# A change to a kernel

A Trainium2 kernel in raw Bass. Each change is traced through the code before it is run; then its result is given, and at the end why.

## The inputs

From the reference program:

~~~python
D_MODEL = 1024
BATCH = 1
SEQ = 2048
DEPTH = 1
PLE_DIM = 256
HEAD_DIM = 64
DIFF_HEADS = 4
DIFF_QK = 2 * HEAD_DIM
DIFF_V = 2 * HEAD_DIM
DIFF_WIDTH = DIFF_HEADS * DIFF_V
DIL_HEADS = 8
DIL_WIDTH = DIL_HEADS * HEAD_DIM
DIL_PATTERNS = ((128, 1), (512, 4), (2048, 16))
MIX_WIDTH = DIFF_WIDTH + DIL_WIDTH
Q_BLOCK = 128
NORM_EPS = 1e-6
MASK_VALUE = -1e30
IN_SPLIT_SIZES = (
    DIFF_HEADS * DIFF_QK,
    DIFF_HEADS * DIFF_QK,
    DIFF_WIDTH,
    DIL_WIDTH,
    DIL_WIDTH,
    DIL_WIDTH,
    MIX_WIDTH,
)
IN_WIDTH = sum(IN_SPLIT_SIZES)
IN_SPLIT_IDX = tuple(int(v) for v in np.cumsum(IN_SPLIT_SIZES)[:-1])
N_MIXERS = 4
EPS = 1e-6
NEG = -1e30
BIG = 1e30
T5_BUCKETS = 32
T5_MAX_DIST = 128
ATTN_HEADS = 16
HEAD_DIM_2 = D_MODEL // ATTN_HEADS
KV_HEADS = 4
GQA = ATTN_HEADS // KV_HEADS
SWA_WINDOW = 128
RWKV_HEAD = 64
RWKV_HEADS = D_MODEL // RWKV_HEAD
RWKV_LORA_W = 64
RWKV_LORA_A = 64
RWKV_GN_EPS = 64e-5
NSA_CMP_LEN = 32
NSA_CMP_STRIDE = 16
LRU_C = 8.0
def setup_inputs(seed=0):
    out = dict(first_inputs(seed))
    for name, value in second_inputs(seed + 1).items():
        if name != "x":
            out[name + "_2"] = value
    return out
def setup_inputs(seed=0):
    import zlib
    import numpy as np
    out = dict(_drawn_inputs(seed))
    spreads = {}
    factors = {'mix_norm_g': 4.568,
     'diff_q_norm_g': 8.0,
     'diff_k_norm_g': 8.0,
     'lambda_q1': 7.343,
     'lambda_k2': 8.0,
     'diff_sub_norm_g': 8.0,
     'dil_q_norm_g': 8.0,
     'dil_k_norm_g': 8.0,
     'ple_norm_g': 200.0,
     'norm_g_2': 6.755,
     'a_sinks_2': 64.0}
    for name, (base, spread) in spreads.items():
        noise = np.random.default_rng([zlib.crc32(name.encode()), seed]).standard_normal(out[name].shape)
        drawn = base * np.exp(spread * noise) if base else spread * noise
        out[name] = __import__('jax').numpy.asarray(drawn.astype(out[name].dtype))
    for name, factor in factors.items():
        out[name] = (out[name] * factor).astype(out[name].dtype)
    return out
~~~

## The kernel

This version passes the check below. Parts that the changes do not touch are left out, as marked.

~~~python
import math
from contextlib import ExitStack
import numpy as np
import concourse.bass as bass
from concourse import mybir
ALU = mybir.AluOpType
ACT = mybir.ActivationFunctionType
F32 = mybir.dt.float32
F32R = mybir.dt.float32r
BF16 = mybir.dt.bfloat16
AX_X = mybir.AxisListType.X
P = 128
S = 2048
D = 1024
KT = D // P
NT = S // P
HD = 64
BANK = 512
# ... lines 19 to 22 left out
Q_HEADS = 16
KV_HEADS = 4
GROUP = Q_HEADS // KV_HEADS
WIN = 2 * P
BUCKETS = 32
SPREAD = 3 * P
class Phase:
    def __init__(self, nc, name):
        self.nc, self.name, self.stack, self.counters = nc, name, ExitStack(), []
    def __enter__(self):
        return self
    def __exit__(self, *e):
        return self.stack.__exit__(*e)
    def sb(self, name, shape, dt=F32):
        return self.stack.enter_context(self.nc.sbuf_tensor(f"{self.name}_{name}", shape, dt))
    def banks(self, name, n):
        return self.stack.enter_context(self.nc.psum_tensor(f"{self.name}_{name}", [P, n, BANK], F32))
    def sem(self, name):
        self.counters.append(self.stack.enter_context(self.nc.semaphore(f"{self.name}_{name}")))
        return self.counters[-1]
    def sems(self, name, n):
        return [self.sem(f"{name}{i}") for i in range(n)]
    def block(self):
        self.stack.callback(self.clear)
        return self.stack.enter_context(self.nc.Block())
    def clear(self):
        nums = sorted(counter.num for counter in self.counters)
        first = nums[0]
        for num, following in zip(nums, nums[1:] + [None]):
            if following != num + 1:
                self.nc.gpsimd.sem_clear(range(first, num + 1))
                first = following
def column(v):
    return v.rearrange("(n one) -> n one", one=1)
def row_on_all(v, n):
    return v.partition_broadcast(n)
# ... lines 59 to 62 left out
    carry = ph.sb("carry", [P, KT, D])
# ... lines 64 to 68 left out
        block = ph.block()
# ... lines 70 to 84 left out
class InOutputs:
    def __init__(self, cols, rows, z1):
        self.cols = cols
        self.rows_v = rows.rearrange("(quarter t p) (ct n) -> ct quarter p t n", t=4, p=P, n=P)
        self.z_v = z1.rearrange("t p ct n -> ct p t n")
# ... lines 90 to 102 left out
class SwaOutputs:
    def __init__(self, q2, k2, v2, z2):
        self.q_v = q2.rearrange("t (part e) h n -> part h e t n", part=2)
        self.k_v = k2.rearrange("t e part h n -> part h e t n")
        self.v_v = v2.rearrange("(quarter t p) (ct n) -> ct quarter p t n", t=4, p=P, n=P)
        self.z_v = z2.rearrange("t (half e) ct n -> ct half e t n", half=2)
    def stores(self, kind):
        return 4 if kind in ("split_scaled", "split") else 2 if kind == "silu_cols" else 1
    def store(self, sp, kind, col, k, stage, arrived):
        ct, tiles = k // 4, slice(4 * (k % 4), 4 * (k % 4) + 4)
        if kind == "rows":
            sp.dma_start(self.v_v[ct][k % 4], stage.rearrange("p (t n) -> p t n", n=P)).then_inc(arrived, 16)
        else:
            for part in range(2):
                side, j, half = place_of(2 * (2 * (col - 6) + ct) + part)
                sp.dma_start(self.z_v[4 * side + j][half][:, tiles],
                             stage[part * HD:(part + 1) * HD].rearrange("p (t n) -> p t n", n=P)).then_inc(arrived, 16)
    def store_part(self, eng, kind, col, k, part, stage, arrived):
        ct, tiles = k // 4, slice(4 * (k % 4), 4 * (k % 4) + 4)
        view, first = (self.q_v, 2 * (2 * col + ct)) if kind == "split_scaled" else (self.k_v, 2 * ct)
        for half in range(2):
            eng.dma_start(view[part][first + half][:, tiles],
                          stage[half * HD:(half + 1) * HD].rearrange("p (t n) -> p t n", n=P)).then_inc(arrived, 16)
# ... lines 126 to 129 left out
SWA_PAIRS = [((6, "silu_cols"), (7, "silu_cols")), ((4, "split"), (0, "split_scaled")),
# ... lines 131 to 133 left out
FORMS = 7
QUAD_OUT = 4
class StrassenInputs:
    def __init__(self, ph, lasting, x, w, pairs, carry):
        self.pairs = pairs
        self.x_t = x.rearrange("(t p) n -> t p n", p=P)
        self.w_b = w.rearrange("(kt p) (b n) -> b p kt n", p=P, n=BLK)
        self.w_raw = carry[:, 0:4].rearrange("p (j a) (b n) -> p j (a b) n", j=2, n=BLK)
        self.x_first = carry[:, 4:8]
        self.x_second = ph.sb("x_second", [P, 4, D])
        self.gain_t = ph.sb("gain_t", [P, KT])
        self.inv = ph.sb("inv", [P, NT])
        self.half_down = ph.sb("half_down", [P, 1])
        self.x_loaded = ph.sems("x_loaded", 8)
        self.w_loaded = ph.sems("w_loaded", 4)
        self.x_later_loaded = lasting.sems(ph.name + "_x_later_loaded", 8)
        self.w_later_loaded = lasting.sems(ph.name + "_w_later_loaded", 4)
        self.gain_t_loaded = ph.sem("gain_t_loaded")
# ... lines 152 to 165 left out
    def load_w(self, sp, pair, n):
        arrived = (self.w_later_loaded if pair else self.w_loaded)[n]
        k_half, c_half = slice(4 * (n % 2), 4 * (n % 2) + 4), slice((n // 2) * P, (n // 2 + 1) * P)
        for j in range(2):
            block = self.pairs[pair % len(self.pairs)][j][0]
            sp.dma_start(self.w_raw[:, j, k_half, c_half], self.w_b[block][:, k_half, c_half]).then_inc(arrived, 16)
    def load_x(self, sp, t):
        sp.dma_start(self.slot(t), self.x_t[t]).then_inc((self.x_loaded if t < 8 else self.x_later_loaded)[t % 8], 16)
# ... lines 174 to 176 left out
def first_projection(nc, c, x, gain, w, outputs, next_loads, lasting, qk):
    PAIRS_IN_ALL = 2 * len(IN_PAIRS)
    PLAIN = 8
    PRODUCTS = PLAIN + FORMS * (PAIRS_IN_ALL - 1)
# ... lines 181 to 226 left out
        at = users.index(final_no(pair_of(n), final_of(n), j))
# ... lines 228 to 270 left out
        form = form_of(n)
        return 14 * (pair_of(n) - 1) + (0, 0, 2, 4, 6, 8, 12)[form] + (2 * j + 1 if form == 5 else j + 1)
    stored = lasting.sems("p_stored", ROOMS)
    with Phase(nc, "p") as ph:
        ident, heads2, eps = c["ident"], c["heads2"], c["eps"]
        inputs = StrassenInputs(ph, ph, x, w, IN_PAIRS, c["carry"])
        inv, half_down, gain_t = inputs.inv, inputs.half_down, inputs.gain_t
        y_hi = ph.sb("y_hi", [P, FORMS, 4, BANK], F32R)
        y_lo = ph.sb("y_lo", [P, FORMS, 4, BANK], F32R)
# ... lines 280 to 287 left out
        stat = ph.sb("stat", [P, NT])
# ... lines 289 to 308 left out
        x_lo_made = ph.sem("x_lo_made")
        acc_full = ph.sem("acc_full")
# ... lines 311 to 323 left out
        block = ph.block()
# ... lines 325 to 793 left out
        def _(pe):
# ... lines 795 to 830 left out
            for n in range(PRODUCTS):
                g, form = pair_of(n), form_of(n)
                for j in range(2):
                    if j == 0:
                        pe.wait_ge(x_lo_made, n + 1)
# ... lines 836 to 855 left out
                    mm.then_inc(acc_full, 1)
# ... lines 857 to 862 left out
            if row_at(PRODUCTS - 1) is not None:
                turn_rows(PRODUCTS - 1, 1)
            if norm_at(PRODUCTS - 1) is not None:
                sum_squares(PRODUCTS - 1)
    return wait_all_stored
class SwaInputs(StrassenInputs):
    READY = 7
    def __init__(self, ph, lasting, x, w, pairs, carry):
        super().__init__(ph, lasting, x, w, pairs, carry)
        self.first_normed = ph.sem("first_normed")
# ... lines 873 to 879 stand in the diff
    RING = 3
    READY = inputs.READY
# ... lines 882 to 890 left out
    def emptied(g, i, j):
        upto = QUAD_OUT * g + i
        return 16 * sum(outputs.stores(kind_of(n // QUAD_OUT, j)) for n in range(upto))
# ... lines 894 to 898 left out
    split_at = {28: 0, 29: 1, 34: 3, 35: 4, 36: 5, 37: 6}
# ... lines 900 to 905 stand in the diff
        return late + early
# ... lines 907 to 911 left out
    def wait_low_room(eng, g, i, j):
        before = QUAD_OUT * g + i
        if before == 0:
            return
        last = (before - 1) // QUAD_OUT, (before - 1) % QUAD_OUT, j
        if kind_of(last[0], j) in SPLITS:
            eng.wait_ge(stored[j], emptied(g, i, j))
        elif kind_of(last[0], j) == "rows":
# ... lines 920 to 924 left out
    stored = lasting.sems("s_stored", 2)
    def wait_stored(eng):
        for j in range(2):
            eng.wait_ge(stored[j], emptied(PAIRS_IN_ALL, 0, j))
# ... lines 929 to 936 stand in the diff
        u_b = ph.sb("u_b", [P, 2, BANK])
        out_hi = ph.sb("out_hi", [P, 2, BANK])
        out_lo = ph.sb("out_lo", [P, 2, BANK])
        t2 = ph.sb("t2", [P, 2, 4, P])
        acc = ph.banks("acc", 4)
        aux = ph.banks("aux", 4)
        rooted = ph.sem("rooted")
# ... lines 944 to 955 left out
        x_lo_made = ph.sem("x_lo_made")
        acc_full = ph.sem("acc_full")
# ... lines 958 to 962 left out
        staged = ph.sems("staged", 2)
        block = ph.block()
# ... lines 965 to 979 left out
        def _(sp):
            def store(g, i):
                c_half, t_half = SIDE_OF_FINAL[i]
                for j in range(2):
# ... lines 984 to 988 left out
                    if kind in SPLITS:
                        outputs.store_part(sp, kind, col, k, 1, out_lo[:, j], stored[j])
                    else:
# ... lines 992 to 1005 stand in the diff
            pool.tensor_scalar(rest, sq_sums[:, READY:NT], 1.0 / D, EPS, ALU.mult, ALU.add).then_inc(rooted, 1)
            pool.wait_ge(rooted, 1)
            pool.tensor_tensor(rest, rest, half_down[:, 0:1].to_broadcast([P, NT - READY]), ALU.pow).then_inc(inverted, 1)
            for n in range(PRODUCTS):
                g, form = n // FORMS, n % FORMS
                if form < 4 and g + 1 < PAIRS_IN_ALL:
                    pool.wait_ge(x_lo_made, FORMS * g + form + 4)
                    inputs.load_w(pool, g + 1, (2, 1, 0, 3)[form])
                if n in x_loads_at:
# ... lines 1015 to 1020 stand in the diff
                g, form = m // FORMS, m % FORMS
# ... lines 1022 to 1026 left out
                if m >= RING:
                    act.wait_ge(acc_full, 2 * (m - RING) + 2)
                act.activation(x_hi[:, m % RING], inputs.place(place), ACT.Copy).then_inc(x_hi_made, 1)
            def make_first_hi(half):
                act.wait_ge(inputs.first_kept, 2 * READY)
                kts = slice(2 * half, 2 * half + 2)
                act.activation(y_at(y_hi, 0, ALL)[:, kts], y_raw(0, ALL)[:, kts], ACT.Copy).then_inc(y_hi_made, 1)
            def scale_rows(t):
                act.wait_ge(inverted, 1)
                inputs.wait_x(act, t)
                act.activation(inputs.slot(t), inputs.slot(t), ACT.Copy, scale=inv[:, t:t + 1]).then_inc(normed, 1)
            def make_t2_hi(half, n):
                act.wait_ge(t2_made, 2 * half + n + 1)
                if half == 1:
                    act.wait_ge(acc_full, 2 * (SECOND - FORMS + 2) + 2)
                act.activation(y_at(y_hi, 2, part_of(half, n)), t2_at(half, n), ACT.Copy).then_inc(y_hi_made, 1)
            def make_y_hi(half, form):
                if half == 1:
                    act.wait_ge(acc_full, 2 * (SECOND - FORMS + form) + 2)
# ... lines 1046 to 1056 left out
                act.activation(y_at(y_hi, form, ALL), y_raw(RAW_OF_FORM[form], ALL), ACT.Copy).then_inc(y_hi_made, 1)
            def keep_p1(g, j):
                act.wait_ge(acc_full, 2 * FORMS * g + j + 1)
                if g >= 1:
                    act.wait_ge(summed, sums(g - 1, 6, j))
                act.activation(u_a[:, j], bank_of(FORMS * g, j), ACT.Copy, scale=scale_of(g, j)).then_inc(p1_kept, 1)
            def finish(g, i, j):
# ... lines 1064 to 1068 left out
                if kind == "silu_cols":
                    act.activation(out_hi[:, j], out_lo[:, j], ACT.Silu).then_inc(staged[j], 1)
# ... lines 1071 to 1075 left out
                else:
                    act.activation(out_hi[:, j].bitcast(F32R), out_lo[:, j], ACT.Copy).then_inc(z_hi_made, 1)
                    c_half, t_half = SIDE_OF_FINAL[i]
                    act.wait_ge(z_hi_made, hi_no[g, i, j])
                    outputs.store_part(act, kind, SWA_PAIRS[g % len(SWA_PAIRS)][j][0],
                                       4 * c_half + 2 * (g // len(SWA_PAIRS)) + t_half, 0, out_hi[:, j], stored[j])
# ... lines 1082 to 1094 left out
            finish(0, 0, 1)
            make_x_hi(3)
# ... lines 1097 to 1102 stand in the diff
                    elif form in FINAL_OF_FORM:
                        finish(g, FINAL_OF_FORM[form], j)
# ... lines 1105 to 1112 left out
                elif n in split_at:
                    make_y_hi(1, split_at[n])
        @block.vector
        def _(dve):
            def make_x_lo(m):
                dve.wait_ge(x_hi_made, m + 1)
                dve.tensor_tensor(x_lo[:, m % RING], inputs.place(PLACE_OF_FORM[m % FORMS]),
                                  x_hi[:, m % RING].bitcast(F32), ALU.subtract).then_inc(x_lo_made, 1)
# ... lines 1121 to 1124 left out
            def sum_s2(g):
                wait_summed(dve, g, 1)
                dve.wait_ge(x_lo_made, FORMS * g + 1)
                dve.tensor_tensor(inputs.place(0), inputs.place(2), inputs.place(0), ALU.subtract).then_inc(x_summed, 1)
            def sum_s4(g):
                wait_summed(dve, g, 2)
                dve.wait_ge(x_lo_made, FORMS * g + 2)
                dve.tensor_tensor(inputs.place(1), inputs.place(1), inputs.place(0), ALU.subtract).then_inc(x_summed, 1)
            def sum_s3(g):
                wait_summed(dve, g, 3)
                dve.wait_ge(x_lo_made, FORMS * g + 3)
                dve.tensor_tensor(inputs.place(0), inputs.place(3), inputs.place(0), ALU.subtract).then_inc(x_summed, 1)
            def make_first_lo(half):
                dve.wait_ge(y_hi_made, half + 1)
                kts = slice(2 * half, 2 * half + 2)
                dve.tensor_tensor(y_at(y_lo, 0, ALL)[:, kts], y_raw(0, ALL)[:, kts],
                                  y_at(y_hi, 0, ALL)[:, kts].bitcast(F32), ALU.subtract).then_inc(y_lo_made, 1)
# ... lines 1142 to 1161 left out
            def sum_t3_t4(half, n):
                part = part_of(half, n)
                dve.wait_ge(t2_made, 2 * half + n + 1)
                dve.wait_ge(y_lo_made, y_need[half][1])
                dve.tensor_tensor(y_raw(0, part), t2_at(half, n), y_raw(0, part), ALU.subtract).then_inc(t3_made, 1)
                dve.tensor_tensor(y_raw(1, part), y_raw(1, part), t2_at(half, n), ALU.subtract).then_inc(t4_made, 1)
            def make_t2_lo(half, n):
                dve.wait_ge(y_hi_made, y_need[half][1] + n + 1)
                part = part_of(half, n)
# ... lines 1171 to 1310 left out
DIL_HEADS = 8
LAM_INIT = 0.2
class DiffInputs:
    QUAD = 4 * P
    QUADS = S // QUAD
    def __init__(self, ph, cols, carry):
        self.cols = cols
        self.k_raw = carry[:, 0:2]
        self.q_raw = carry[:, 2:4].rearrange("p a (b n) -> p a b n", b=2)
        self.k_loaded = ph.sem("diff_k_loaded")
        self.q_loaded = ph.sems("diff_q_loaded", 2)
# ... lines 1322 to 1329 left out
        for half in range(2):
# ... lines 1331 to 1333 left out
    def load_first(self, sp):
        self.load_q(sp, 0)
        self.load_k(sp, 0)
        self.load_q(sp, 1)
class DilatedBias:
# ... lines 1339 to 1341 left out
    def __init__(self, ph, carry):
        self.tables = ph.sb("tables", [P, 2, 4, 2 * P], F32R)
        self.own = ph.sb("own", [P, 2, 4, P], F32R)
        self.slopes = ph.sb("slopes", [P, self.FACTORS, 3 * HD], F32R)
        self.near = ph.sb("near", [P, 2, self.WIDE])
        self.raw = carry[:, 4:8].rearrange("p (a b) n -> p a (b n)", a=2)
        self.counted = ph.sem("counted")
        self.made = ph.sem("made")
        self.raw_loaded = ph.sems("raw_loaded", 2)
    def load_first(self, sp, cols):
        for item in range(2):
            sp.dma_start(self.raw[:, item], cols[(BQ, BK)[item]]).then_inc(self.raw_loaded[item], 16)
# ... lines 1354 to 1360 left out
    def fill(self, pool, ident, piece):
        near, tables, own, slopes = self.near[:, 0], self.tables, self.own, self.slopes
# ... lines 1363 to 1395 left out
def diff_attention(nc, c, inputs, wait_z_stored, lambdas, cols, rows, a_rows, a_sums, a_squares, bias):
    VW = 2 * HD
# ... lines 1398 to 1403 left out
    with Phase(nc, "d") as ph:
        ident = c["ident"]
        k_raw, q_raw, k_loaded, q_loaded = inputs.k_raw, inputs.q_raw, inputs.k_loaded, inputs.q_loaded
# ... lines 1407 to 1413 left out
        w_t = ph.sb("w_t", [P, 2, NT, P])
# ... lines 1415 to 1420 left out
        unused = ph.sb("unused", [P, VW])
        lam_in = ph.sb("lam_in", [P, 4, HD])
        lam = ph.sb("lam", [P, 8])
        score = ph.banks("score", 4)
# ... lines 1425 to 1429 left out
        counted = ph.sem("counted")
# ... lines 1431 to 1453 left out
        block = ph.block()
# ... lines 1455 to 1551 left out
        def _(act):
# ... lines 1553 to 1563 left out
            def exp(m, s):
# ... lines 1565 to 1567 left out
                act.activation(e[:, m % 3, s], e[:, m % 3, s], ACT.Exp, bias=neg_top[:, m % 2, s:s + 1], scale=-1.0,
                               accum_out=sums).then_inc(exped, 1)
# ... lines 1570 to 1750 left out
def dilated_attention(nc, c, cols, rows, o_parts, bias, w_next, a_sums, a_squares, root):
    PAIRS = DIL_HEADS // 2
# ... lines 1753 to 1755 left out
    WIN = 2 * P
# ... lines 1757 to 1761 left out
    SLOTS = 16
# ... lines 1763 to 1783 left out
    with Phase(nc, "l") as ph:
# ... lines 1785 to 1796 left out
        score = ph.banks("score", 4)
# ... lines 1798 to 1817 left out
        block = ph.block()
# ... lines 1819 to 1929 left out
        def _(act):
# ... lines 1931 to 1936 left out
            def exp(u):
# ... lines 1938 to 1941 left out
                for h in range(2):
                    act.activation(e[:, u % 4, h, 0:width(n)], score[:, 2 * (n % 2) + h, scores_of(n, j)], ACT.Exp,
                                   bias=stage[:, u % SLOTS, 2 * HD + h:2 * HD + h + 1],
                                   accum_out=stage[:, u % SLOTS, 2 * HD + 2 + h:2 * HD + 3 + h]).then_inc(exped, 1)
# ... lines 1946 to 2102 left out
class CarriedWeights:
    def __init__(self, ph, name, matrix, carry):
        self.src = matrix.rearrange("(kt p) n -> kt p n", p=P)
        self.raw = carry
        self.loaded = ph.sem(f"{name}_loaded")
    def load(self, sp, kt):
        sp.dma_start(self.raw[:, kt], self.src[kt]).then_inc(self.loaded, 16)
class SplitWeights:
    def __init__(self, ph, carried, extra=None):
        self.carried = carried
        self.hi = ph.sb("w_hi", [P, KT, D], F32R)
        self.lo = ph.sb("w_lo", [P, KT, D], F32R)
        self.hi_made = ph.sem("w_hi_made")
        self.lo_made = ph.sems("w_lo_made", 2)
# ... lines 2117 to 2130 left out
    mm = pe.matmul(out, left[0], right[0], start=first, stop=False)
    mm = pe.matmul(out, left[0], right[1], start=False, stop=False)
    return pe.matmul(out, left[1], right[0], start=False, stop=last)
def merge_and_project(nc, c, x, sub_gain, w_mine, w_next, a_rows, root, o_parts, z1, x2, sq_sums, t5_table, choice,
                      by_distance, tables_out, early):
    PAIRS = DIL_HEADS // 2
# ... lines 2137 to 2141 left out
    AHEAD = 3
    with Phase(nc, "m") as ph:
# ... lines 2144 to 2148 left out
        xt = ph.sb("xt", [P, AHEAD, D])
# ... lines 2150 to 2152 left out
        y_hi = ph.sb("y_hi", [P, 2, KT, P], F32R)
        y_lo = ph.sb("y_lo", [P, 2, KT, P], F32R)
        small = ph.sb("small", [P, 6, 3, DIL_HEADS])
        unused = ph.sb("unused", [P, D])
# ... lines 2157 to 2162 left out
        tables = c["carry"][:, 4:8].rearrange("p a (b n) -> p (a b) n", n=WIN)
# ... lines 2164 to 2168 left out
        z_loaded = ph.sems("z_loaded", AHEAD)
        x_loaded = ph.sems("x_loaded", AHEAD)
        gain_loaded = ph.sem("gain_loaded")
# ... lines 2172 to 2198 left out
        block = ph.block()
        @block.sync
        def _(sp):
# ... lines 2202 to 2211 left out
            def load_x(t):
                sp.dma_start(xt[:, t % AHEAD], x_t[t]).then_inc(x_loaded[t % AHEAD], 16)
# ... lines 2214 to 2400 left out
        def _(pe):
            w_hi, w_lo = w.hi, w.lo
# ... lines 2403 to 2454 left out
class GateInputs:
    AHEAD = 4
    def __init__(self, ph, x2, emb, norm_gain, xt):
        self.x2_t = x2.rearrange("(t p) d -> t p d", p=P)
        self.emb_t = emb.rearrange("(t p) d -> t p d", p=P)
        self.norm_gain = norm_gain
        self.xt = xt
        self.et = ph.sb("et", [P, self.AHEAD, emb.shape[1]])
        self.gain_all = ph.sb("gain_all", [P, D])
        self.x_loaded = ph.sems("x_loaded", self.AHEAD)
        self.gain_loaded = ph.sem("gain_loaded")
# ... lines 2466 to 2471 left out
def gate_and_embed(nc, c, sq_sums, w_mine, emb, w_proj, early, x3, sq_sums3, swa_inputs, swa_gain):
# ... lines 2473 to 2476 left out
    with Phase(nc, "g") as ph:
# ... lines 2478 to 2482 left out
        xt, et, gain_all = early.xt, early.et, early.gain_all
        x_loaded, gain_loaded = early.x_loaded, early.gain_loaded
# ... lines 2485 to 2515 left out
        block = ph.block()
# ... lines 2517 to 2700 left out
PAIRS = Q_HEADS // 2
STEPS = NT * PAIRS
LATE = 22
K_RING = 3
V_RING = 4
# ... lines 2706 to 2715 left out
    last = quarter == 3
    return t, n, quarter, last
def turn_uses():
# ... lines 2719 to 2732 left out
    for u in range(-3, STEPS + LATE):
# ... lines 2734 to 2739 left out
        if side_at(u, 7) is not None:
            by_dve += 1
# ... lines 2742 to 2748 stand in the diff
        self.sink_loaded = ph.sem("sink_loaded")
# ... lines 2750 to 2787 stand in the diff
        e = ph.sb("e", [P, 3, 2, WIN + 2])
        e_t = ph.sb("e_t", [P, E_SLOTS, 2, GROUP, P])
        neg = ph.sb("neg", [P, 3, 2])
        total = ph.sb("total", [P, Q_HEADS])
        inv = ph.sb("inv", [P, 2, 8])
        inv_hi = ph.sb("inv_hi", [P, 8], F32R)
        inv_parts = ph.sb("inv_parts", [P, 2, ROWS])
# ... lines 2795 to 2822 stand in the diff
        turned = ph.sem("turned")
        moved_act = ph.sem("moved_act")
# ... lines 2825 to 2842 left out
        stored = ph.sems("stored", 2)
        block = ph.block()
        move_sem = {"act": moved_act, "dve": moved_dve}
        def first_key(t):
            return P if t == 0 else 0
        def heads_of(s):
            return e_t[:, s // 2 % E_SLOTS, :, 2 * (s % 2):2 * (s % 2) + 2]
        def wait_moved(eng, use):
            who, n = moved[use]
# ... lines 2852 to 2900 stand in the diff
                        sp.wait_ge(stored[t % 2], 16 * (t // 2))
                        load_x(t)
# ... lines 2903 to 2908 left out
        def _(pool):
            def make_y_lo(hh):
                t, at = hh // 2, slice(4 * (hh % 2), 4 * (hh % 2) + 4)
# ... lines 2912 to 2921 stand in the diff
                    pool.wait_ge(inv_turned, m - 1)
                pool.tensor_copy(inv_hi[:, :], inv[:, m % 2]).then_inc(inv_hi_made, 1)
# ... lines 2924 to 2927 left out
            def root(t):
                pool.wait_ge(squared, t + 1)
                pool.tensor_scalar(stat[:, t % 2, 1:2], stat[:, t % 2, 0:1], 1.0 / D, EPS, ALU.mult, ALU.add)\
                    .then_inc(meaned, 1)
                pool.wait_ge(meaned, t + 1)
                pool.tensor_tensor(stat[:, t % 2, 2:3], stat[:, t % 2, 1:2], half_down[:, 0:1], ALU.pow)\
# ... lines 2934 to 2951 left out
            pool.wait_ge(power_set, 1)
# ... lines 2953 to 2960 stand in the diff
                    root((u - 20) // 8)
        @block.scalar
        def _(act):
            def exp(s):
                t, p = s // PAIRS, s % PAIRS
                at = slice(first_key(t), WIN + 1)
# ... lines 2967 to 2969 left out
                if s >= PAIRS:
                    act.wait_ge(inverted, (s - PAIRS) // 4 + 1)
                for j in range(2):
                    act.activation(e[:, s % 3, j, at], e_in[:, 2 * p + j, at], ACT.Exp, bias=neg[:, s % 3, j:j + 1], scale=-1.0,
                                   accum_out=total[:, 2 * p + j:2 * p + j + 1]).then_inc(exped, 1)
            def move(s):
                t = s // PAIRS
                blocks = slice(first_key(t) // P, 2)
                act.wait_ge(turned, s + 1)
                if s // 2 >= E_SLOTS:
# ... lines 2980 to 2988 stand in the diff
                if t >= 2:
                    act.wait_ge(projected, 2 * (t - 1))
                act.activation(y_hi[:, t % 2, at], y[:, at], ACT.Copy).then_inc(y_hi_made, 1)
            def square(t):
# ... lines 2993 to 3014 stand in the diff
            def bias_and_top(s):
                t, p = s // PAIRS, s % PAIRS
                at = slice(first_key(t), WIN)
                if s == 0:
                    dve.wait_ge(tables_loaded, 64)
                dve.wait_ge(scored, s + 1)
                if s >= PAIRS:
                    dve.wait_ge(exped, 2 * (s - PAIRS + 1))
                elif s >= 3:
                    dve.wait_ge(exped, 2 * (s - 2))
                for j in range(2):
                    h = 2 * p + j
                    dve.tensor_tensor_reduce(e_in[:, h, at], score[:, s % 2, j * WIN + at.start:(j + 1) * WIN],
                                             tables[:, h, at], -1.0, less[:, h:h + 1], ALU.add, ALU.min,
# ... lines 3029 to 3043 left out
            def spread_rows(m):
# ... lines 3045 to 3050 left out
                dve.tensor_tensor(inv_rows[0:ROWS, :].rearrange("p (j n) -> p j n", j=GROUP),
# ... lines 3052 to 3054 left out
            def norm(m):
                t, at = m // 2, slice(4 * (m % 2), 4 * (m % 2) + 4)
                dve.wait_ge(inv_spread, m + 1)
                dve.wait_ge(z_loaded[t % 2], 16 * (t // 2 + 1))
                if m >= 1:
                    dve.wait_ge(gated, m)
                dve.tensor_tensor(z_inv[:, :], z[:, t % 2, at].rearrange("p k n -> p (k n)"),
                                  turn[:, use_no[("b", m)] % 2], ALU.mult).then_inc(moved_dve, 1)
                wait_moved(dve, ("b", m))
                dve.wait_ge(valued, m + 1)
                if m >= 2:
                    dve.wait_ge(y_lo_made, m - 1)
                dve.tensor_tensor(y[:, at].rearrange("p k n -> p (k n)"), out[:, m % 2], z_inv[:, :], ALU.mult)                   .then_inc(gated, 1)
            def add(t, n):
                at = slice(n * BANK, (n + 1) * BANK)
# ... lines 3070 to 3072 left out
                dve.tensor_tensor(xt[:, t % 2, at], acc[:, n], xt[:, t % 2, at], ALU.add).then_inc(added, 1)
            def scale(t):
                dve.wait_ge(rooted, t + 1)
                if t == 0:
                    dve.wait_ge(gain_loaded, 16)
                dve.scalar_tensor_tensor(out=xt[:, t % 2], in0=xt[:, t % 2], scalar=stat[:, t % 2, 2:3],
                                         in1=gain_all, op0=ALU.mult, op1=ALU.mult).then_inc(scaled, 1)
# ... lines 3080 to 3082 left out
            dve.tensor_copy(e_in[:, :, WIN:WIN + 1], less[:, :].unsqueeze(2)).then_inc(sink_set, 1)
# ... lines 3084 to 3098 left out
                    scale((u - 21) // 8)
        @block.tensor
# ... lines 3101 to 3109 stand in the diff
                if s >= 2:
                    pe.wait_ge(biased, 2 * (s - 1))
                now, old = t % K_RING, (t - 1) % K_RING
# ... lines 3113 to 3119 stand in the diff
                t = s // PAIRS
                use = use_no[("e", s)]
# ... lines 3122 to 3124 left out
                for j in range(2):
                    for n in range(first_key(t) // P, 2):
# ... lines 3127 to 3129 left out
            def values(m):
                t, side = m // 2, m % 2
                if side == 0:
                    pe.wait_ge(v_loaded[t % V_RING], 16 * (t // V_RING + 1))
# ... lines 3134 to 3156 left out
            def project(t, n, quarter, last):
                if t == 0 and n == 0:
                    pe.wait_ge(w_lo_made, 2 * quarter + 2)
# ... lines 3160 to 3184 left out
def build(nc, a, choice, result):
    def scratch(name, *shape):
        return nc.dram_tensor(name, shape, F32, kind="Internal").ap()
# ... lines 3188 to 3191 left out
    x2, x3 = scratch("x2", S, D), scratch("x3", S, D)
    q2, k2 = scratch("q2", NT, P, Q_HEADS, P), scratch("k2", NT, HD, 2, KV_HEADS, P)
    v2, z2 = scratch("v2", S, KV_HEADS * HD), scratch("z2", NT, P, KT, P)
    by_distance = scratch("by_distance", Q_HEADS, SPREAD)
    tables = scratch("tables", P, Q_HEADS, WIN)
    with Phase(nc, "k") as ph:
# ... lines 3198 to 3201 left out
        window_inputs = WindowInputs(ph, tables, a["a_w_out_2"], a["a_sinks_2"], c["carry"])
# ... lines 3203 to 3206 left out
        sq_sums = ph.sb("sq_sums", [P, NT])
# ... lines 3208 to 3210 left out
        sq_sums3 = ph.sb("sq_sums3", [P, NT])
        with Phase(nc, "b") as held:
            bias = DilatedBias(held, c["carry"])
            diff_attention(nc, c, diff_inputs, wait_z_stored, [a[f"lambda_{n}"] for n in ("q1", "k1", "q2", "k2")], cols, rows, a_rows, a_sums,
                           a_squares, bias)
            dilated_attention(nc, c, cols, rows, o_parts, bias, w_merge, a_sums, a_squares, root)
            held.clear()
        with Phase(nc, "j") as swa_held:
            swa_inputs = SwaInputs(swa_held, ph, x3, a["a_w_in_2"], SWA_PAIRS, c["carry"])
            with Phase(nc, "e") as held:
                early = GateInputs(held, x2, a["p"], a["ple_norm_g"], swa_inputs.x_second)
                merge_and_project(nc, c, a["x"], a["diff_sub_norm_g"], w_merge, w_gate, a_rows, root, o_parts, z1, x2,
                                  sq_sums, a["t5_table_2"], choice, by_distance, tables, early)
# ... lines 3224 to 3233 stand in the diff
    from concourse.bass_utils import run_bass_kernel_spmd as _run
    nc = _bacc.Bacc("TRN2", target_bir_lowering=False, num_devices=1)
# ... lines 3236 to 3245 left out
    result = nc.dram_tensor("result", (1, S, D), F32, kind="ExternalOutput").ap()
    build(nc, args, choice, result[0])
    r = _run(nc, [arrays], core_ids=[0])
    return r.results[0]["result"]
~~~

## The check

Each version is built for the chip and then run in the instruction-level simulator with its race detector on. The run must end, and the outputs must be finite and agree with the reference within bounds. A version can fail by a data race, a semaphore race, a deadlock, NaN or inf, wrong values, a read of memory that it has not written, or a refusal by the build. The simulator fills memory that was never written with NaN and refuses most reads of bytes that still belong to an earlier tile.

## Change 1, to the kernel above

~~~diff
--- before.py
+++ after.py
@@ -873,7 +873,7 @@
         self.first_summed = ph.sem("first_summed")
         self.first_kept = ph.sem("first_kept")
         self.first_t1_made = ph.sem("first_t1_made")
-def second_projection(nc, c, inputs, outputs, next_inputs, lasting, sq_sums):
+def second_projection(nc, c, inputs, outputs, next_inputs, handed, lasting, sq_sums):
     PAIRS_IN_ALL = 2 * len(SWA_PAIRS)
     PRODUCTS = FORMS * PAIRS_IN_ALL
     SECOND = FORMS * len(SWA_PAIRS)
@@ -900,6 +900,8 @@
     t2_steps = {30: 0, 31: 1, 32: 2, 33: 3}
     tables_at = {43: 0, 46: 1, 50: 2, 53: 3}
     LAST = PAIRS_IN_ALL - 1, QUAD_OUT - 1
+    LAST_GROUP = PRODUCTS - FORMS
+    weights_at = {LAST_GROUP + 1: 0, LAST_GROUP + 2: 1, LAST_GROUP + 4: 2, LAST_GROUP + 5: 3}
     def x_ops_at(n):
         late = [n + RING - 1] if n >= FORMS and n % FORMS == 0 else []
         early = [n + RING] if n + RING < PRODUCTS and n % FORMS != FORMS - 1 else []
@@ -929,8 +931,7 @@
     with Phase(nc, "s") as ph:
         ident = c["ident"]
         inv, half_down, gain_t = inputs.inv, inputs.half_down, inputs.gain_t
-        y_hi = ph.sb("y_hi", [P, FORMS, 4, BANK], F32R)
-        y_lo = ph.sb("y_lo", [P, FORMS, 4, BANK], F32R)
+        y_hi, y_lo = handed.y_hi, handed.y_lo
         x_hi = ph.sb("x_hi", [P, RING, 2, 4, P], F32R)
         x_lo = ph.sb("x_lo", [P, RING, 2, 4, P], F32R)
         u_a = ph.sb("u_a", [P, 2, BANK])
@@ -992,14 +993,22 @@
                         outputs.store(sp, kind, col, k, out_hi[:, j], stored[j])
             for n in range(PRODUCTS):
                 g, form = n // FORMS, n % FORMS
+                used_up = n - 1 - LAST_GROUP
+                if 2 <= used_up < handed.WEIGHT_FORMS:
+                    sp.wait_ge(handed.w_lo_made, handed.BLOCKS * (used_up - 1))
+                    handed.load_w(sp, used_up, next_inputs.w_t)
+                elif used_up >= handed.WEIGHT_FORMS:
+                    sp.wait_ge(acc_full, 2 * n)
+                    for t in range(2):
+                        (handed.load_queries if used_up == handed.WEIGHT_FORMS else handed.load_keys)(sp, t)
                 if form in FINAL_OF_FORM:
                     store(g, FINAL_OF_FORM[form])
                 if n in tables_at:
                     sp.wait_ge(y_lo_made, y_need[1][6])
                     next_inputs.load_tables(sp, tables_at[n])
-                if n == PRODUCTS - 3:
-                    sp.wait_ge(x_lo_made, PRODUCTS)
-                    next_inputs.load_first(sp)
+                if n == LAST_GROUP - 5:
+                    for form in range(2):
+                        handed.load_w(sp, form, next_inputs.w_t)
         @block.gpsimd
         def _(pool):
             rest = inv[:, READY:NT]
@@ -1015,6 +1024,8 @@
                     pool.wait_ge(y_lo_made, y_need[0][6])
                     pool.wait_ge(acc_full, 2 * n)
                     inputs.load_x(pool, x_loads_at[n])
+            for n in range(handed.WEIGHT_FORMS * handed.BLOCKS):
+                handed.make_w_lo(pool, n)
         @block.scalar
         def _(act):
             def make_x_hi(m):
@@ -1097,6 +1108,11 @@
             make_x_hi(4)
             for n in range(2, PRODUCTS):
                 g, form = n // FORMS, n % FORMS
+                if n in weights_at:
+                    used_up = weights_at[n]
+                    act.wait_ge(acc_full, 2 * (LAST_GROUP + used_up) + 2)
+                    for block in range(handed.BLOCKS * used_up, handed.BLOCKS * (used_up + 1)):
+                        handed.make_w_hi(act, block)
                 for j in range(2):
                     if form == 0:
                         keep_p1(g, j)
@@ -2742,7 +2758,6 @@
             moved["b", side_at(u, 7)] = ("dve", by_dve)
     return uses, moved
 class WindowInputs:
-    SLOTS = 4
     def __init__(self, ph, tables_in, w_out, sinks, carry):
         self.sinks = sinks
         self.sink = ph.sb("sink", [P, Q_HEADS])
@@ -2750,38 +2765,70 @@
         self.tables_in = tables_in
         self.w_t = w_out.rearrange("(side half j e) n -> side j half e n", side=2, half=2, j=4)
         self.tables = carry[:, 4:8].rearrange("p a (b n) -> p (a b) n", n=WIN)
-        self.w_raw = carry[:, 0:4]
+        self.tokens = carry[:, 0:4]
         self.tables_loaded = ph.sem("tables_loaded")
-        self.w_loaded = ph.sems("w_out_loaded", self.SLOTS)
-    def load_w(self, sp, n):
-        for half in range(2):
-            sp.dma_start(self.w_raw[half * HD:(half + 1) * HD, n % self.SLOTS], self.w_t[n // 4][n % 4][half])\
-              .then_inc(self.w_loaded[n % self.SLOTS], 16)
     def load_tables(self, sp, quarter):
         heads = slice(4 * quarter, 4 * quarter + 4)
         if quarter == 0:
             sp.dma_start(self.sink[:, :], row_on_all(self.sinks, P)).then_inc(self.sink_loaded, 16)
         sp.dma_start(self.tables[:, heads], self.tables_in[:, heads]).then_inc(self.tables_loaded, 16)
-    def load_first(self, sp):
-        for n in range(2):
-            self.load_w(sp, n)
-def window_and_project(nc, c, inputs, wait_gates_stored, q2, k2, v2, z2, x3, final_gain, result):
+class HandedOver:
+    WEIGHT_FORMS = 4
+    BLOCKS = 2
+    def __init__(self, ph, x_second, q2, k2):
+        self.y_hi = ph.sb("y_hi", [P, FORMS, 4, BANK], F32R)
+        self.y_lo = ph.sb("y_lo", [P, FORMS, 4, BANK], F32R)
+        self.w_raw = x_second
+        self.q_t, self.k_t = q2, k2
+        weights = slice(0, self.WEIGHT_FORMS)
+        self.w_hi = self.y_hi[:, weights].rearrange("p f (a b) n -> p (f a) (b n)", b=2)
+        self.w_lo = self.y_lo[:, weights].rearrange("p f (a b) n -> p (f a) (b n)", b=2)
+        self.q = [part[:, self.WEIGHT_FORMS].rearrange("p a (b n) -> p (a b) n", n=P) for part in (self.y_hi, self.y_lo)]
+        self.k = self.y_hi[:, self.WEIGHT_FORMS + 1:FORMS].rearrange("p f (r a) (g n) -> p (f r) a g n", a=2, n=P)
+        self.w_loaded = ph.sems("w_out_loaded", self.WEIGHT_FORMS)
+        self.w_hi_made = ph.sem("w_out_hi_made")
+        self.w_lo_made = ph.sem("w_out_lo_made")
+        self.q_loaded = ph.sems("q_loaded", 2)
+        self.k_loaded = ph.sems("k_loaded", K_RING)
+    def raw_of(self, n):
+        return self.w_raw[:, n % (2 * self.BLOCKS)]
+    def load_w(self, sp, form, w_t):
+        for n in range(self.BLOCKS * form, self.BLOCKS * (form + 1)):
+            for half in range(2):
+                sp.dma_start(self.raw_of(n)[half * HD:(half + 1) * HD], w_t[n // 4][n % 4][half])\
+                  .then_inc(self.w_loaded[form], 16)
+    def make_w_hi(self, act, n):
+        form = n // self.BLOCKS
+        act.wait_ge(self.w_loaded[form], 32 * self.BLOCKS)
+        act.activation(self.w_hi[:, n], self.raw_of(n), ACT.Copy).then_inc(self.w_hi_made, 1)
+    def make_w_lo(self, pool, n):
+        pool.wait_ge(self.w_hi_made, n + 1)
+        pool.tensor_tensor(self.w_lo[:, n], self.raw_of(n), self.w_hi[:, n].bitcast(F32), ALU.subtract)\
+            .then_inc(self.w_lo_made, 1)
+    def load_keys(self, sp, t):
+        for half in range(2):
+            sp.dma_start(self.k[half * HD:(half + 1) * HD, t % K_RING].bitcast(F32), self.k_t[t])\
+              .then_inc(self.k_loaded[t % K_RING], 16)
+    def load_queries(self, sp, t):
+        sp.dma_start(self.q[t % 2].bitcast(F32), self.q_t[t]).then_inc(self.q_loaded[t % 2], 16)
+def window_and_project(nc, c, inputs, handed, wait_gates_stored, v2, z2, x3, final_gain, result):
     x_t = x3.rearrange("(t p) d -> t p d", p=P)
     res_t = result.rearrange("(t p) d -> t p d", p=P)
-    SLOTS = inputs.SLOTS
     ROWS = P
     v_t = v2.rearrange("(t p) n -> t p n", p=P)
     uses, moved = turn_uses()
     use_no = {use: n for n, use in enumerate(uses)}
     with Phase(nc, "w") as ph:
         ident = c["ident"]
-        w_hi = ph.sb("w_hi", [P, KT, D], F32R)
-        w_lo = ph.sb("w_lo", [P, KT, D], F32R)
-        tables, w_raw, tables_loaded, w_loaded = inputs.tables, inputs.w_raw, inputs.tables_loaded, inputs.w_loaded
-        q = ph.sb("q", [P, 2, Q_HEADS, P], F32R)
-        k = ph.sb("k", [P, K_RING, 2, KV_HEADS, P], F32R)
+        w_hi, w_lo, q, k = handed.w_hi, handed.w_lo, handed.q, handed.k
         v = ph.sb("v", [P, V_RING, KV_HEADS * HD])
-        z = ph.sb("z", [P, 2, KT, P])
+        y_hi, y_lo = (handed.y_lo[:, form].rearrange("p (t h) (k n) -> p t (h k) n", t=2, n=P) for form in (5, 6))
+        inv_rows = handed.y_hi[:, 6, 2]
+        z = handed.w_raw[:, 0:2].rearrange("p t (k n) -> p t k n", n=P)
+        y = handed.w_raw[:, 2].rearrange("p (k n) -> p k n", n=P)
+        z_inv = handed.w_raw[:, 3, 0:BANK]
+        tables, tables_loaded = inputs.tables, inputs.tables_loaded
+        q_loaded, k_loaded, w_lo_made = handed.q_loaded, handed.k_loaded, handed.w_lo_made
         sink, sink_loaded = inputs.sink, inputs.sink_loaded
         less = ph.sb("less", [P, Q_HEADS])
         e_in = ph.sb("e_in", [P, Q_HEADS, WIN + 2])
@@ -2795,28 +2842,18 @@
         mask = ph.sb("mask", [P, GROUP])
         spread_plain = ph.sb("spread_plain", [P, P])
         spread = ph.sb("spread", [P, P], F32R)
-        inv_rows = ph.sb("inv_rows", [P, BANK], F32R)
-        z_inv = ph.sb("z_inv", [P, BANK])
-        y = ph.sb("y", [P, KT, P])
-        y_hi = ph.sb("y_hi", [P, 2, KT, P], F32R)
-        y_lo = ph.sb("y_lo", [P, 2, KT, P], F32R)
-        gain_all, xt = w_raw[:, 1], w_raw[:, 2:4]
+        unused, gain_all, xt = inputs.tokens[:, 0], inputs.tokens[:, 1], inputs.tokens[:, 2:4]
         half_down = ph.sb("half_down", [P, 1])
         stat = ph.sb("stat", [P, 2, 3])
         score = ph.banks("score", 2)
         turn = ph.banks("turn", 2)
         out = ph.banks("out", 2)
         acc = ph.banks("acc", 2)
-        q_loaded = ph.sems("q_loaded", 2)
-        k_loaded = ph.sems("k_loaded", K_RING)
         v_loaded = ph.sems("v_loaded", V_RING)
         z_loaded = ph.sems("z_loaded", 2)
         x_loaded = ph.sems("x_loaded", 2)
-        q_first_loaded = ph.sem("q_first_loaded")
         gain_loaded = ph.sem("gain_loaded")
         sink_set = ph.sem("sink_set")
-        w_hi_made = ph.sem("w_hi_made")
-        w_lo_made = ph.sem("w_lo_made")
         scored = ph.sem("scored")
         biased = ph.sem("biased")
         exped = ph.sem("exped")
@@ -2852,49 +2889,31 @@
             eng.wait_ge(move_sem[who], n)
         @block.sync
         def _(sp):
-            def load_keys(t):
-                for half in range(2):
-                    sp.dma_start(k[half * HD:(half + 1) * HD, t % K_RING].bitcast(F32), k2[t])\
-                      .then_inc(k_loaded[t % K_RING], 16)
-            def load_queries(t, heads=slice(0, Q_HEADS)):
-                sp.dma_start(q[:, t % 2, heads].bitcast(F32), q2[t][:, heads]).then_inc(q_loaded[t % 2], 16)
             def load_values(t):
                 sp.dma_start(v[:, t % V_RING], v_t[t]).then_inc(v_loaded[t % V_RING], 16)
             def load_gates(t):
                 sp.dma_start(z[:, t % 2], z2[t]).then_inc(z_loaded[t % 2], 16)
             def load_x(t):
                 sp.dma_start(xt[:, t % 2], x_t[t]).then_inc(x_loaded[t % 2], 16)
-            def load_w(n):
-                if n >= SLOTS:
-                    sp.wait_ge(w_lo_made, n - SLOTS + 1)
-                inputs.load_w(sp, n)
             def store(t):
                 sp.wait_ge(scaled, t + 1)
                 sp.dma_start(res_t[t], xt[:, t % 2]).then_inc(stored[t % 2], 16)
-            load_keys(0)
-            load_queries(0, slice(4, Q_HEADS))
             load_values(0)
-            load_keys(1)
-            load_queries(1)
             load_values(1)
             wait_gates_stored(sp)
             load_gates(0)
             load_gates(1)
-            for n in range(2, KT):
-                load_w(n)
+            load_x(0)
+            load_x(1)
+            sp.dma_start(gain_all, row_on_all(final_gain, P)).then_inc(gain_loaded, 16)
             for t in range(NT + 2):
                 if t + 2 < NT:
                     sp.wait_ge(scored, PAIRS * (t + 1))
-                    load_keys(t + 2)
-                    load_queries(t + 2)
+                    handed.load_keys(sp, t + 2)
+                    handed.load_queries(sp, t + 2)
                     if t >= 2:
                         sp.wait_ge(valued, 2 * (t - 1))
                     load_values(t + 2)
-                if t == 0:
-                    sp.wait_ge(w_lo_made, KT)
-                    load_x(0)
-                    load_x(1)
-                    sp.dma_start(gain_all, row_on_all(final_gain, P)).then_inc(gain_loaded, 16)
                 if t >= 2:
                     store(t - 2)
                     if t < NT:
@@ -2912,10 +2931,6 @@
                 pool.wait_ge(y_hi_made, hh + 1)
                 pool.tensor_tensor(y_lo[:, t % 2, at], y[:, at], y_hi[:, t % 2, at].bitcast(F32), ALU.subtract)\
                     .then_inc(y_lo_made, 1)
-            def make_w_lo(n):
-                pool.wait_ge(w_hi_made, n + 1)
-                pool.tensor_tensor(w_lo[:, n], w_raw[:, n % SLOTS], w_hi[:, n].bitcast(F32), ALU.subtract)\
-                    .then_inc(w_lo_made, 1)
             def split_inverse(m):
                 pool.wait_ge(inverted, m + 1)
                 if m >= 2:
@@ -2953,8 +2968,6 @@
             for u in range(STEPS + LATE):
                 if side_at(u, 3) is not None:
                     split_inverse(side_at(u, 3))
-                if u < KT:
-                    make_w_lo(u)
                 if side_at(u, 7) is not None:
                     make_y_lo(side_at(u, 7))
                 if u >= 20 and (u - 20) % 8 == 0 and (u - 20) // 8 < NT:
@@ -2980,9 +2993,6 @@
                     act.wait_ge(valued, (s // 2 - E_SLOTS) // 2 + 1)
                 src = turn[:, use_no[("e", s)] % 2].rearrange("p (j k n) -> p k j n", j=2, k=2)
                 act.activation(heads_of(s)[:, blocks], src[:, blocks], ACT.Copy).then_inc(moved_act, 1)
-            def make_w_hi(n):
-                act.wait_ge(w_loaded[n % SLOTS], 32 * (n // SLOTS + 1))
-                act.activation(w_hi[:, n], w_raw[:, n % SLOTS], ACT.Copy).then_inc(w_hi_made, 1)
             def make_y_hi(hh):
                 t, at = hh // 2, slice(4 * (hh % 2), 4 * (hh % 2) + 4)
                 act.wait_ge(gated, hh + 1)
@@ -2993,22 +3003,17 @@
                 act.wait_ge(added, 2 * (t + 1))
                 if t >= 2:
                     act.wait_ge(rooted, t - 1)
-                act.activation(w_raw[:, 0], xt[:, t % 2], ACT.Square, accum_out=stat[:, t % 2, 0:1])\
+                act.activation(unused, xt[:, t % 2], ACT.Square, accum_out=stat[:, t % 2, 0:1])\
                    .then_inc(squared, 1)
-            act.dma_start(q[:, 0, 0:4].bitcast(F32), q2[0][:, 0:4]).then_inc(q_first_loaded, 16)
             act.wait_ge(sink_set, 2)
             for u in range(-3, STEPS + LATE):
                 if 0 <= u + 2 < STEPS:
                     exp(u + 2)
                 if 0 <= u + 1 < STEPS and (u + 1) % 2 == 0:
                     move(u + 1)
-                if 0 <= u < KT:
-                    make_w_hi(u)
                 if side_at(u, 8) is not None:
                     make_y_hi(side_at(u, 8))
                 if u >= 20 and (u - 20) % 8 == 0 and (u - 20) // 8 < NT:
-                    if u == 20:
-                        act.wait_ge(w_lo_made, KT)
                     square((u - 20) // 8)
         @block.vector
         def _(dve):
@@ -3101,9 +3106,7 @@
         def _(pe):
             def scores(s):
                 t, p = s // PAIRS, s % PAIRS
-                if s == 0:
-                    pe.wait_ge(q_first_loaded, 16)
-                if s == 2 or s >= PAIRS and p == 0:
+                if p == 0:
                     pe.wait_ge(q_loaded[t % 2], 16 * (t // 2 + 1))
                 if p == 0:
                     pe.wait_ge(k_loaded[t % K_RING], 32 * (t // K_RING + 1))
@@ -3113,7 +3116,7 @@
                 tiles = slice(now, now + 1) if t == 0 else slice(old, now + 1) if now else slice(old, None, -old)
                 for j in range(2):
                     for n in range(2):
-                        mm = pe.matmul(score[:, s % 2, j * WIN + first_key(t):(j + 1) * WIN], q[:, t % 2, 2 * p + j],
+                        mm = pe.matmul(score[:, s % 2, j * WIN + first_key(t):(j + 1) * WIN], q[t % 2][:, 2 * p + j],
                                        k[:, tiles, n, p // 2], start=(n == 0), stop=(n == 1))
                 mm.then_inc(scored, 1)
             def transposes(s):
@@ -3224,10 +3227,13 @@
                 gate_and_embed(nc, c, sq_sums, w_gate, a["p"], a["w_ple_proj"], early, x3, sq_sums3, swa_inputs,
                                a["norm_g_2"])
                 held.clear()
-            wait_gates_stored = second_projection(nc, c, swa_inputs, SwaOutputs(q2, k2, v2, z2),
-                                                  window_inputs, ph, sq_sums3)
+            with Phase(nc, "h") as held:
+                handed = HandedOver(held, swa_inputs.x_second, q2, k2)
+                wait_gates_stored = second_projection(nc, c, swa_inputs, SwaOutputs(q2, k2, v2, z2),
+                                                      window_inputs, handed, ph, sq_sums3)
+                window_and_project(nc, c, window_inputs, handed, wait_gates_stored, v2, z2, x3, a["final_g_2"], result)
+                held.clear()
             swa_held.clear()
-        window_and_project(nc, c, window_inputs, wait_gates_stored, q2, k2, v2, z2, x3, a["final_g_2"], result)
         ph.clear()
 def kernel(**inputs):
     import concourse.bacc as _bacc
~~~

### Trace

1. Hunks in order.
 - `second_projection` takes `handed`.
 - `LAST_GROUP` and `weights_at` are added.
 - `y_hi`/`y_lo` come from `handed`.
 - The sync loop gains weight, query and key loads and loses `load_first` with its `x_lo_made` wait.
 - Pool gains eight `make_w_lo`.
 - Scalar gains `make_w_hi` at four products.
 - `WindowInputs` loses its weight ring; `carry[:, 0:4]` becomes `tokens`.
 - `HandedOver` is new: two 56 KiB buffers, views of them, and 4+1+1+2+3 semaphores.
 - The window phase aliases w, q, k, y_hi, y_lo, inv_rows, z, y, z_inv onto `handed`.
 - Its own load, split and wait lines go.
 - `scores` waits on `q_loaded` at `p == 0`.
 - `build` nests both phases in "h" inside "j".

2. Numbers. The second projection has 10 column blocks of 256 (4 q, 1 k, 1 v, 4 z), so 5 pairs, `PAIRS_IN_ALL` 10, `PRODUCTS` 70, `SECOND` 35, `LAST_GROUP` 63. Then `weights_at` is {64:0, 65:1, 67:2, 68:3}.

3. Views. `w_hi` is [P,4,4,512] regrouped to [P,8,1024], with f stride 2048 and a stride 1024, so the merge is exact. `q` is form 4 of y_hi and of y_lo, each 16 heads of 128. `k` is forms 5 and 6 of y_hi as four slots of [2,4,128], stride 1024. Slots 0 and 1 are form 5; slot 2 is `y_hi[:, 6, 0:2]`. `inv_rows` is `y_hi[:, 6, 2]`, inside slot 3. Does the extra fourth slot disturb `slice(old, None, -old)`? With now=0, old=2 it gives 2, 0 whether the length is 3 or 4, and `K_RING` 3 never loads slot 3. No overlap.

4. Is a form of y_hi/y_lo still read when overwritten? `make_y_hi(1, form)` waits `2 * (SECOND - FORMS + form) + 2`, so form f is read by the product of that form only. For weights, scalar at n=64 waits acc_full 128: product 63, both j, done. n=68 waits 134: product 66, form 3. `w_lo` is written after `w_hi_made`, hence after the same wait. At n=68 sync has `used_up` 4 and waits 136: products through 67, form 4, then loads q into both halves. At n=69 it waits 138: product 68, form 5, then keys 0 and 1 into slots 0 and 1. Slot 2 (form 6) is first filled in the window phase. Each overwrite follows its last reader.

5. Is `x_second` free when weights 0 to 3 land at n=58? Sync waited `y_need[1][6]` on `y_lo_made` at n=43 to 53. `split_at` puts form 6 last, and y_lo is made on the vector engine, whose queue the Trainium skill gives as strict FIFO. The raw tokens feed only that y split, and each y_lo waits for its y_hi. The same wait already freed `x_first` for the tables. The code of `y_raw` and `slot` is left out, so which forms each half feeds is not printed.

6. Raw ring: `n % 4`. Form 0 uses slots 0,1; form 1 slots 2,3; form 2 slots 0,1. At n=66 (`used_up` 2) sync waits w_lo_made 2, at n=67 waits 4. Each covers the pool read and, through w_hi_made, the scalar read. `w_loaded[form]` receives 2 blocks x 2 halves x 16 = 64, and the wait is 32*2 = 64, one semaphore per form. Exact.

7. Can the added waits form a cycle? Sync at n=66 needs pool blocks 0,1, which need scalar at n=64, which needs product 63 and the n=58 loads. Pool's last loop wait is x_lo_made 7*8+3+4 = 63, so pool reaches the splits. Scalar at 67 needs sync's head of 66; scalar at 68 needs sync's head of 67, which needs scalar at 65. Sync's store of 67 needs scalar's finish of that same trip, which comes after those loads. Sync at 68 needs product 67: x_hi 67 is made in scalar's trip 64, 69 in trip 66; its banks are freed by trip 65, needing only stores already issued. Product 68 likewise needs trip 66. No ring closes.

8. Are `q2[0]`, `q2[1]`, `k2[0]`, `k2[1]` in DRAM before n=68? Tile group `k % 4` is `2 * (g // 5) + t_half`, so tiles 0 to 3 come from groups 0 to 4. `wait_low_room` in group 6, i=1, after a split final in both j, waits `stored[j]` at `emptied(6, 1, j)`, which counts every earlier store by scalar and sync. Sync's later stores follow the output made after that wait. The full total is required, as the Trainium skill asks for DMA completion counts. Stores still flying belong to tiles 8 and above, since q and k are split by t. Ordered.

9. Window waits. `q_loaded[t % 2]` gains 16 per load, wait `16 * (t // 2 + 1)`; t=0 asks 16, t=2 asks 32. `k_loaded` gains 32, asks 32, 64 at t=3. At t=1 key 3 enters slot 0 after scored 16, past the last use of key 0. At the end, t=13 loads tile 15. `project` asks `2 * quarter + 2`, at most 8; pool makes 8.

10. Aliases in the window phase. z is w_raw 0:2, y is slot 2, z_inv is in slot 3; the last pool reads of raw blocks are inside the earlier Block. `xt`, `gain_all`, `unused` lie in `carry[:, 0:4]`, whose last readers are x splits of that same Block, so the removed `w_lo_made` waits at KT have nothing left to guard. `unused` is only written. y_hi/y_lo of the gates sit in y_lo forms 5 and 6, disjoint from q in form 4.

11. Space and clears. The projection keeps its sum, as the buffers only move. The window phase held w 64, q 16, k 12, z 8, y and inv_rows/z_inv 24; now 112 + 16 KiB replace 124, about 4 KiB growth. With carry 32, v 4, e_in and e 22.2, some 4.3 small, the sum is about 190.5 KiB plus 4 KiB per `E_SLOTS`. Its value is left out, so the total cannot be formed; four slots give about 206.5 of 208. Clears of "h" and "j" now follow the window Block, after their last waits.

12. Weighing. No fault is met first. The riskiest access is the early query load into form 4 while product 68 may run, closed by `sp.wait_ge(acc_full, 2 * n)`. The unseen `E_SLOTS` and `slot` leave some doubt. The forecast is a pass.

Verdict before the run: it passes the check (chance of passing: 82 in 100).

### Result

The version failed with a data race.

~~~text
RaceCondition: Single-core race (core 0)
WRITE(w_e_t) without proper synchronization with prior op READ(s_out_hi) that updates k_s_stored0 to 2032, but this WRITE only waited on k_s_stored0 >= 2016 since its last clear or decrement (192 increments before that are not counted). The prior op is SDMA packets on HWDGE queue of SP (qSPDynamicHW) engines 0,1,2,3,4,5,6,7,8,9,10,11,12,13,14,15 (#1035 on engine 0).
Prior Instruction I-28076 :  SP DMACopy wait:S[s_staged0]>=40 out=[dt.float32@z2_set+1049344:[[1024, 64], [131072, 4], [1, 128]]] in=[dt.float32@s_out_hi_set:[[1024, 64], [128, 4], [1, 128]]] queue=qSPDynamicHW mode=Copy oob_is_err=True cce_op=AluOpType.bypass single_packet=False ant_dge_precooked=False  update:S[k_s_stored0]+=16
Current Instruction I-32478 : ACT Activation wait:S[w_turned]>=3 out=[dt.float32@w_e_t_set+1536:[[4096, 128], [1, 256]]] in=[dt.float32@w_turn_set+128:[[1024, 128], [256, 2], [1, 128]], 0, 1, 0] func=ActivationFunctionType.Copy  update:S[w_moved_act]++1
~~~

## Trying a fix

The message names an ACT copy in `move(2)`, `w_turned` >= 3, writing `w_e_t` while SP's last gate DMAs may read `s_out_hi`. Five pairs, twice, give likely 2048 for `stored[0]`; the reported read raises it to 2032, while ACT is ordered only after 2016. Moving w, q, k and z into `handed` lowers `e_t`. Beyond the common base, `out_hi` starts at 32 KiB; v, less, `e_in` and e put `e_t` at 26.2 KiB. Its row of 4096 elements means four slots; element 1536 lies at 32.2 KiB. The Block end does not supply the completion of SP's DMAs; `wait_gates_stored` runs on SP alone. Likely DVE moves odd pairs, so `move(3)` has the same exposure. Waiting on ACT before every `exp` covers both, through `exped`, the transposes and `turned`, and both `stored` semaphores.

~~~diff
--- before.py
+++ after.py
@@ -3006,4 +3006,5 @@
                 act.activation(unused, xt[:, t % 2], ACT.Square, accum_out=stat[:, t % 2, 0:1])\
                    .then_inc(squared, 1)
+            wait_gates_stored(act)
             act.wait_ge(sink_set, 2)
             for u in range(-3, STEPS + LATE):
~~~

ACT now observes the full totals of both `stored` semaphores before any exponential, and every transpose move depends on one. Thus all writes of `e_t` follow the last reads of `out_hi`. The stores were issued in the earlier Block, so the wait cannot form a ring, and it adds no increment or bytes. The remaining risk is another moved buffer or handed-over view in the window phase that the first stop hid; the printed offsets make a pass likely. Chance of passing: 86 in 100.

The patched version passed the check.

The run confirms that once ACT waits for both `stored` totals the race report is gone and no other fault follows; the patched version was not run on a chip. It cures the fault. One sentence of the try needs a correction: `e_t` sits lower only when counted from the start of "w"; in SBUF it moved up, because "w" now starts behind `x_second` and the two buffers of "h". The order is wider than needed: the first exponentials, which touch no byte of `out_hi`, no longer overlap the last stores. Waits before `move(2)` and its odd counterpart would do. The route through `exped` and the transposes rests partly on left-out lines.

## Why change 1 failed

The rule is the Trainium skill's DMA page: the full completion count shows that a DMA is done, so ordering the first writer of its source bytes after that count makes the write safe; here ACT was not so ordered. SP's own wait reaches another engine only through something SP does afterwards, and nothing `move(2)` needs did so: its queries and keys were issued in the projection. Before the change the final stores' source likely lay under late window buffers, written only after the gates had been loaded behind SP's wait. A chip could store exponentials into `z2`; not run there.

The trace in hindsight. Step 11 stopped short. Its sums hold, but it treated "s" and "w" as sizes ("as the buffers only move", "about 4 KiB growth") and never laid one phase's addresses over the other's, though every size beyond the common base and ahead of `out_hi` and `e_t` is printed. The tensors left in "s" keep their place, because `y_hi`/`y_lo` are still allocated ahead of them, now in "h". It is "w" that moved: it now opens inside "h", behind about 128 KiB (`x_second`, `y_hi` and `y_lo`), while only 100 KiB of its own tensors ahead of `e_t` (the weights, `q`, `k` and `z`) went away. So `e_t` rose by about 28 KiB, onto `out_hi`.

Step 8 saw stores still flying, but asked only about tiles 0 to 3 in DRAM; the SBUF source of the last gate stores was not followed. Step 10 checked views of `handed` and `tokens`, not the plain `ph.sb` tensors of "w". The "No fault is met first" of step 12 is false for that reason.

In the earlier passing kernel "w" opened outside "j" and held its weights, `q`, `k` and `z` itself, ahead of `e_t`. Likely `out_hi` then fell under `y_hi`/`y_lo`, written only after `gated`, hence after `z_loaded`; the exact overlap is not shown. The patched version keeps the new layout and puts the missing wait on ACT.

To carry over. When a change moves large buffers out of consecutive phases that share SBUF, recompute the byte offsets of what remains, and for each DMA still in flight at the phase end check that the engine first writing its source bytes waits, directly or through others, for its full completion count.
